# A change to a kernel

A Trainium2 kernel in Tile for eight cores. Each change is traced through the code before it is run; then its result is given, and at the end why.

## The inputs

From the reference program:

~~~python
D_MODEL = 1024
BATCH = 1
SEQ = 1024
DEPTH = 2
N_EVEN = (DEPTH + 1) // 2
N_ODD = DEPTH // 2
EPS = 1e-6
CONF_WIDTH = D_MODEL // 2
CONF_KERNEL = 31
LRU_WIDTH = D_MODEL // 2
LRU_HEADS = 8
LRU_HEAD_DIM = LRU_WIDTH // LRU_HEADS
LRU_CONV = 4
LRU_C = 8.0
AB_IN = 2 * CONF_WIDTH + 2 * LRU_WIDTH
AB_OUT = CONF_WIDTH + LRU_WIDTH
ML_HEADS = 8
ML_V_DIM = D_MODEL
ML_HEAD_V = ML_V_DIM // ML_HEADS
ML_HEAD_QK = ML_HEAD_V // 2
ML_QK_DIM = ML_HEADS * ML_HEAD_QK
ML_CHUNK = 64
ML_IN = 2 * ML_QK_DIM + 2 * ML_V_DIM + 2 * ML_HEADS
D_FF = int(math.ceil(8 * D_MODEL / 3 / 256)) * 256
kernel_name = 'hybrid_conformer_rglru_mlstm_block'
_drawn_inputs = setup_float32
def setup_float32(seed: int = 0) -> dict:
    key = jax.random.key(0)
    ks = iter(jax.random.split(key, 40))
    def nrm(shape, scale):
        return jax.random.normal(next(ks), shape, jnp.float32) * scale
    def gain(shape):
        return 1.0 + nrm(shape, 0.05)
    lam_u = jax.random.uniform(next(ks), (N_EVEN, LRU_WIDTH), jnp.float32, minval=0.9, maxval=0.999)
    lam_base = lam_u ** (1.0 / LRU_C)
    lru_lambda = jnp.log(lam_base) - jnp.log1p(-lam_base)
    ml_b_in = nrm((N_ODD, ML_IN), 0.02)
    f_bias = jnp.linspace(3.0, 6.0, ML_HEADS, dtype=jnp.float32) + nrm((N_ODD, ML_HEADS), 0.1)
    ml_b_in = ml_b_in.at[:, ML_IN - ML_HEADS:].set(f_bias)
    return {
        'x': nrm((BATCH, SEQ, D_MODEL), 1.0),
        'pre_mix_g': gain((DEPTH, D_MODEL)),
        'post_mix_g': gain((DEPTH, D_MODEL)),
        'pre_ffn_g': gain((DEPTH, D_MODEL)),
        'post_ffn_g': gain((DEPTH, D_MODEL)),
        'ab_w_in': nrm((N_EVEN, D_MODEL, AB_IN), D_MODEL ** -0.5),
        'ab_b_in': nrm((N_EVEN, AB_IN), 0.02),
        'conf_conv_w': nrm((N_EVEN, CONF_KERNEL, CONF_WIDTH), CONF_KERNEL ** -0.5),
        'conf_conv_b': nrm((N_EVEN, CONF_WIDTH), 0.02),
        'conf_ln_g': gain((N_EVEN, CONF_WIDTH)),
        'conf_ln_b': nrm((N_EVEN, CONF_WIDTH), 0.02),
        'lru_conv_w': nrm((N_EVEN, LRU_CONV, LRU_WIDTH), LRU_CONV ** -0.5),
        'lru_conv_b': nrm((N_EVEN, LRU_WIDTH), 0.02),
        'lru_w_a': nrm((N_EVEN, LRU_HEADS, LRU_HEAD_DIM, LRU_HEAD_DIM), LRU_HEAD_DIM ** -0.5),
        'lru_b_a': nrm((N_EVEN, LRU_HEADS, LRU_HEAD_DIM), 0.02),
        'lru_w_x': nrm((N_EVEN, LRU_HEADS, LRU_HEAD_DIM, LRU_HEAD_DIM), LRU_HEAD_DIM ** -0.5),
        'lru_b_x': nrm((N_EVEN, LRU_HEADS, LRU_HEAD_DIM), 0.02),
        'lru_lambda': lru_lambda,
        'ab_w_out': nrm((N_EVEN, AB_OUT, D_MODEL), AB_OUT ** -0.5),
        'ml_w_in': nrm((N_ODD, D_MODEL, ML_IN), D_MODEL ** -0.5),
        'ml_b_in': ml_b_in,
        'ml_head_g': gain((N_ODD, ML_V_DIM)),
        'ml_w_out': nrm((N_ODD, ML_V_DIM, D_MODEL), ML_V_DIM ** -0.5),
        'ffn_w_gate': nrm((DEPTH, D_MODEL, D_FF), D_MODEL ** -0.5),
        'ffn_w_up': nrm((DEPTH, D_MODEL, D_FF), D_MODEL ** -0.5),
        'ffn_w_down': nrm((DEPTH, D_FF, D_MODEL), D_FF ** -0.5),
    }
def setup_float32(seed=0):
    import zlib
    import numpy as np
    out = dict(_drawn_inputs(seed))
    spreads = {}
    factors = {'lru_b_a': 8.0, 'lru_b_x': 8.0}
    for name, (base, spread) in spreads.items():
        noise = np.random.default_rng([zlib.crc32(name.encode()), seed]).standard_normal(out[name].shape)
        drawn = base * np.exp(spread * noise) if base else spread * noise
        out[name] = __import__('jax').numpy.asarray(drawn.astype(out[name].dtype))
    for name, factor in factors.items():
        out[name] = (out[name] * factor).astype(out[name].dtype)
    return out
def setup_inputs():
    return {k: jnp.asarray(v).astype(jnp.bfloat16) for k, v in setup_float32(0).items()}
~~~

## The kernel

This version passes the check below.

~~~python
from concourse import mybir
import concourse.bass as bass
BF = mybir.dt.bfloat16
F32 = mybir.dt.float32
AF = mybir.ActivationFunctionType
OP = mybir.AluOpType
GROUPS = [list(range(8))]
EPS = 1e-6
D = 1024
NF = 22
HALO = 32
TK = 128 + HALO
def input_shard_spec():
    return {}
def kernel(tc, ins, outs):
    nc = tc.nc
    import contextlib
    with contextlib.ExitStack() as es:
        _build(tc, nc, ins, outs[0], es)
class _InOrder:
    def __init__(self, tc, eng):
        self._tc, self._eng = tc, eng
    def __getattr__(self, name):
        f = getattr(self._eng, name)
        def call(*a, **k):
            return self._tc.keep_in_program_order(f(*a, **k))
        return call
def _build(tc, nc, ins, out, es):
    cp = es.enter_context(tc.sbuf_pool(name="const", bufs=1))
    ws = es.enter_context(tc.sbuf_pool(name="wstream", bufs=12))
    sp = es.enter_context(tc.sbuf_pool(name="work", bufs=1))
    pA_cm = tc.sbuf_pool(name="phA", bufs=1)
    pA = pA_cm.__enter__()
    pb = es.enter_context(tc.psum_pool(name="pb", bufs=6))
    po = es.enter_context(tc.psum_pool(name="po", bufs=1))
    V, S, G, T, SY = (_InOrder(tc, e) for e in (nc.vector, nc.scalar, nc.gpsimd, nc.tensor, nc.sync))
    def bank(name, shape=(128, 512), dt=F32):
        return pb.tile(list(shape), dt, name=name, tag="b")
    def obanks(name):
        return [po.tile([128, 512], F32, name=f"{name}{n}", tag=f"o{n}") for n in range(2)]
    chain = []
    dflt = [4]
    def wdma(out_, in_, depth=None):
        depth = depth or dflt[0]
        ins_ = SY.dma_start(out=out_, in_=in_)
        if len(chain) >= depth:
            tc.add_manual_dep(ins_.ins, chain[-depth].ins.name,
                              mybir.DependencyInfo(mybir.DependencyClass.Sync, mybir.DependencyReason.DATA),
                              reason="throttle")
        chain.append(ins_)
    def wtile(name, shape=(128, 8, 512)):
        return ws.tile(list(shape), BF, name=name, tag="w")
    wab = ins["ab_w_in"][0]
    x = ins["x"]
    xm = sp.tile([128, D], BF, name="xm")
    xh = pA.tile([HALO, D], BF, name="xh")
    w_rec = wtile("w_rec")
    w_cf = [wtile(f"w_cf{p}") for p in range(2)]
    w_gin = wtile("w_gin")
    diag = [wtile(f"diag{b}", (128, 4, 128, 8)) for b in range(4)]
    def col_load(dst, c0, n, k0=0, k1=8):
        wdma(dst, wab[k0 * 128:k1 * 128, c0:c0 + n].rearrange("(k p) c -> p k c", p=128), depth=3)
    col_load(w_rec[:, 0:4, 0:256], 1536, 256, 0, 4)
    pid = nc.sync.partition_id()
    SY.dma_start(out=xm[:], in_=x[0, bass.ds(pid * 128, 128), :])
    SY.dma_start(out=xh[:], in_=x[0, bass.ds(((pid + 7) % 8) * 128 + 128 - HALO, HALO), :])
    col_load(w_rec[:, 4:8, 0:256], 1536, 256, 4, 8)
    col_load(w_rec[:, :, 256:512], 1536 + 256, 256)
    SB = cp.tile([128, 128], BF, name="SB")
    SR = cp.tile([128, 512], BF, name="SR")
    SB2 = cp.tile([128, 128], BF, name="SB2")
    V.memset(SB[:], 0.0)
    V.memset(SB2[:], 0.0)
    V.memset(SR[:], 0.0)
    O_AB, O_LC, O_BA, O_BX, O_CC, O_Q, O_IF = 0, 16, 20, 24, 128, 132, 136
    stgB = cp.tile([36, 128], BF, name="stgB")
    stgC = cp.tile([32, 128], BF, name="stgC")
    R_LW, R_PM, R_LAM = 0, 16, 32
    R_G, R_B, R_PF, R_HG = 0, 4, 8, 24
    for r0, n, src in (
            (R_PM, 16, ins["pre_mix_g"][:, :].rearrange("l (k p) -> (l k) p", p=128)),
            (R_LAM, 4, ins["lru_lambda"][0, :].rearrange("(b c) -> b c", c=128)),
            (R_LW, 16, ins["lru_conv_w"][0].rearrange("j (b c) -> (j b) c", c=128))):
        S.dma_start(out=stgB[r0:r0 + n, :], in_=src)
    for r0, n, src in (
            (O_AB, 16, ins["ab_b_in"][0, :].rearrange("(b c) -> b c", c=128)),
            (O_LC, 4, ins["lru_conv_b"][0, :].rearrange("(b c) -> b c", c=128)),
            (O_BA, 4, ins["lru_b_a"][0].rearrange("(b q) e -> b (q e)", q=2)),
            (O_BX, 4, ins["lru_b_x"][0].rearrange("(b q) e -> b (q e)", q=2))):
        S.dma_start(out=SB[r0:r0 + n, :], in_=src)
    identf = cp.tile([128, 128], F32, name="identf")
    G.memset(identf[:], 1.0)
    G.affine_select(out=identf[:], in_=identf[:], compare_op=OP.is_equal, fill=0.0, base=0,
                    pattern=[[-1, 128]], channel_multiplier=1)
    stgA = cp.tile([124, 128], BF, name="stgA")
    G.dma_start(out=stgA[:], in_=ins["conf_conv_w"][0].rearrange("j (b c) -> (j b) c", c=128))
    Z = cp.tile([128, 2, 8, 8], F32, name="Z")
    G.memset(Z[:], 1.0)
    for a in range(2):
        G.affine_select(out=Z[:, a], in_=Z[:, a], compare_op=OP.is_equal, fill=0.0, base=-a,
                        pattern=[[1, 8], [-1, 8]], channel_multiplier=0)
    o512 = cp.tile([128, 128], BF, name="o512")
    V.memset(o512[:], 1.0 / 512)
    wz = cp.tile([128, 512], BF, name="wz")
    V.memset(wz[:], 0.0)
    ones1 = cp.tile([1, 8], BF, name="ones1")
    V.memset(ones1[:], 1.0)
    warmed = []
    def warm(n, cols=512):
        warmed.append(1)
        w = bank(f"warm{len(warmed)}")
        for _ in range(n):
            T.matmul(w[:, 0:cols], lhsT=o512[:], rhs=wz[:, 0:cols], start=True, stop=True)
    warm(5)
    for b in range(4):
        V.memset(diag[b][:, 3, 0, 7:8], 0.0)
    wa_bd = pA.tile([128, 2, 4, 128], BF, name="wa_bd")
    V.memset(wa_bd[:], 0.0)
    ident = cp.tile([128, 128], BF, name="ident")
    V.tensor_copy(ident[:], identf[:])
    mhalf = cp.tile([128, 1], F32, name="mhalf")
    V.memset(mhalf[:], -0.5)
    identE = pA.tile([128, 128, 8], BF, name="identE")
    V.tensor_copy(identE[:], ident[:].unsqueeze(2).to_broadcast([128, 128, 8]))
    taps = cp.tile([128, 4, 32], BF, name="taps")
    V.memset(taps[:, :, 31:32], 0.0)
    onesf = cp.tile([128, 128], F32, name="onesf")
    V.memset(onesf[:], 1.0)
    for j, nm in enumerate(("lru_w_a", "lru_w_x")):
        for q in range(2):
            G.dma_start(out=wa_bd[64 * q:64 * q + 64, j, :, 64 * q:64 * q + 64],
                        in_=ins[nm][0].rearrange("(b q) d e -> q d b e", q=2)[q])
    actj = cp.tile([1, 2], F32, name="actj")
    def act_table(fn):
        S.activation(actj[:, 0:1], ones1[:, 0:1], fn)
    act_table(AF.Softplus)
    for c0, o in ((0, 0), (512, 256)):
        col_load(w_cf[0][:, :, o:o + 256], c0, 256)
    oh = cp.tile([128, 2, 8], F32, name="oh")
    SY.dma_start(out=oh[:], in_=Z[:, :, bass.ds(pid, 1), :].rearrange("p a o t -> p (a o) t"))
    hcol = cp.tile([8, 1], F32, name="hcol")
    with nc.allow_non_contiguous_dma(reason="one column"):
        SY.dma_start(out=hcol[:], in_=identf[0:8, bass.ds(pid, 1)])
    for c0, o in ((256, 0), (768, 256)):
        col_load(w_cf[1][:, :, o:o + 256], c0, 256)
    col_load(w_gin[:, :, 0:256], 1024, 256)
    col_load(w_gin[:, :, 256:512], 1024 + 256, 256)
    def load_sq(name, src):
        ts = []
        for k0 in (0, 4):
            t = wtile(f"{name}_{k0}", (128, 4, D))
            for kk in range(4):
                r0 = (k0 + kk) * 128
                wdma(t[:, kk, :], src[r0:r0 + 128, :])
            ts.append(t)
        return ts
    gbt = {}
    def load_gb(nm, l):
        t = sp.tile([128, D], BF, name=f"{nm}{l}", tag="gb", bufs=2)
        wdma(t[:], ins[nm][l:l + 1, :].to_broadcast([128, D]))
        gbt[nm, l] = t
    FC = [(i * 4, min(4, NF - i * 4)) for i in range(6)]
    def load_ffn(l):
        res = []
        for f0, n in FC:
            if f0:
                dflt[0] = 4
            ts = []
            for nm in ("ffn_w_gate", "ffn_w_up"):
                t = wtile(f"{nm}{l}_{f0}")
                for k0 in range(0, 8, 2):
                    wdma(t[:, k0:k0 + 2, 0:128 * n],
                         ins[nm][l, k0 * 128:(k0 + 2) * 128, f0 * 128:(f0 + n) * 128].rearrange("(k p) n -> p k n", p=128))
                ts.append(t)
            t = wtile(f"wd{l}_{f0}", (128, 4, D))
            for j0 in range(n):
                wdma(t[:, j0, :], ins["ffn_w_down"][l, (f0 + j0) * 128:(f0 + j0 + 1) * 128, :])
            ts.append(t)
            res.append(ts)
        return res
    ml = ins["ml_w_in"][0]
    def load_ml(name, c0):
        t = wtile(name)
        for k0 in range(0, 8, 2):
            wdma(t[:, k0:k0 + 2, :], ml[k0 * 128:(k0 + 2) * 128, c0:c0 + 512].rearrange("(k p) c -> p k c", p=128))
        return t
    w_o0 = load_sq("wo0", ins["ab_w_out"][0])
    load_gb("post_mix_g", 0)
    ffw0 = load_ffn(0)
    load_gb("post_ffn_g", 0)
    dflt[0] = 3
    w_ig = cp.tile([128, 8, 16], BF, name="w_ig")
    with nc.allow_non_contiguous_dma(reason="16 gate columns"):
        wdma(w_ig[:], ml[:, 3072:3088].rearrange("(k p) c -> p k c", p=128))
    w_k = load_ml("w_k", 512)
    w_v = [load_ml("w_v0", 1024), load_ml("w_v1", 1536)]
    w_q = load_ml("w_q", 0)
    w_og = [load_ml("w_og0", 2048), load_ml("w_og1", 2560)]
    w_o1 = load_sq("wo1", ins["ml_w_out"][0])
    load_gb("post_mix_g", 1)
    ffw1 = load_ffn(1)
    load_gb("post_ffn_g", 1)
    def rsq(ms0, ms1, name, p=128):
        t = sp.tile([128, 1], F32, name=name + "e", tag="rsqe", bufs=4)
        if ms1 is None:
            V.tensor_scalar(t[0:p], ms0, EPS, None, op0=OP.add)
        else:
            V.scalar_tensor_tensor(t[0:p], ms0, EPS, ms1, op0=OP.add, op1=OP.add)
        r = sp.tile([128, 1], F32, name=name + "r", tag="rsqr", bufs=4)
        G.tensor_tensor(out=r[0:p], in0=t[0:p], in1=mhalf[0:p], op=OP.pow)
        return r
    junkA = sp.tile([128, D], BF, name="junkA")
    junkD = sp.tile([128, 512], BF, name="junkD")
    junkV = pA.tile([128, 512], BF, name="junkV")
    pvB = bank("pvB", (128, 1024), BF)
    T.transpose(pvB[:, 0:36], stgB[:], ident[0:36, 0:36])
    vec = cp.tile([128, 36], F32, name="vec")
    V.tensor_copy(vec[:], pvB[:, 0:36])
    taps4 = cp.tile([128, 4, 4], BF, name="taps4")
    V.tensor_copy(taps4[:].rearrange("p b j -> p j b"), vec[:, R_LW:R_LW + 16].rearrange("p (j b) -> p j b", b=4))
    lam = cp.tile([128, 4], F32, name="lam")
    S.activation(lam[:], vec[:, R_LAM:R_LAM + 4], AF.Softplus, scale=-1.0)
    V.tensor_scalar(lam[:], lam[:], 2.0, None, op0=OP.mult)
    msm = sp.tile([128, 2], F32, name="msm")
    S.activation(junkA[:, 0:512], xm[:, 0:512], AF.Square, scale=1.0 / 32, accum_out=msm[:, 0:1])
    V.scalar_tensor_tensor(junkV[:], xm[:, 512:1024], 1.0 / D, xm[:, 512:1024], op0=OP.mult, op1=OP.mult,
                           accum_out=msm[:, 1:2])
    ce = sp.tile([128, 1], F32, name="ce0", tag="ce", bufs=2)
    V.scalar_tensor_tensor(ce[:], msm[:, 0:1], EPS, msm[:, 1:2], op0=OP.add, op1=OP.add)
    rm = sp.tile([128, 1], F32, name="rm")
    G.tensor_tensor(out=rm[:], in0=ce[:], in1=mhalf[:], op=OP.pow)
    msh = sp.tile([HALO, 1], F32, name="msh")
    S.activation(junkA[0:HALO, :], xh[:], AF.Square, scale=1.0 / 32, accum_out=msh[:])
    act_table(AF.Tanh)
    warm(3)
    pvA = bank("pvA", (128, 1024), BF)
    T.transpose(pvA[:, 0:124], stgA[:], ident[0:124, 0:124])
    V.tensor_scalar(taps[:, :, 0:31].rearrange("p b j -> p j b"), pvA[:, 0:124].rearrange("p (j b) -> p j b", b=4),
                    0.5, None, op0=OP.mult)
    rh = rsq(msh[:], None, "rh", HALO)
    warm(5)
    xbm = pA.tile([128, D], BF, name="xbm")
    V.tensor_scalar(xbm[:], xm[:], rm[:], None, op0=OP.mult)
    xbh = pA.tile([HALO, D], BF, name="xbh")
    V.tensor_scalar(xbh[:], xh[:], rh[0:HALO], None, op0=OP.mult)
    xT = pA.tile([128, 8, TK], BF, name="xT")
    ptm = [bank(f"ptm{n}", (128, 4, 128), BF) for n in range(2)]
    pth_ = bank("pth_", (128, 8, HALO), BF)
    for k in range(8):
        T.transpose(ptm[k // 4][:, k % 4, :], xbm[:, k * 128:(k + 1) * 128], ident[:])
    for k in range(8):
        T.transpose(pth_[:, k, :], xbh[:, k * 128:(k + 1) * 128], ident[0:HALO, 0:HALO])
    V.tensor_mul(xT[:, 0:4, HALO:TK], ptm[0][:], vec[:, R_PM:R_PM + 4].unsqueeze(2).to_broadcast([128, 4, 128]))
    for k in range(4, 8):
        S.activation(xT[:, k, HALO:TK], ptm[1][:, k - 4, :], AF.Copy, scale=vec[:, R_PM + k:R_PM + k + 1])
    V.tensor_mul(xT[:, :, 0:HALO], pth_[:], vec[:, R_PM:R_PM + 8].unsqueeze(2).to_broadcast([128, 8, HALO]))
    G.dma_start(out=SB2[0:4, :], in_=ins["conf_conv_b"][0, :].rearrange("(b c) -> b c", c=128))
    G.dma_start(out=SB2[4:8, :], in_=ins["ml_b_in"][0, 0:512].rearrange("(b c) -> b c", c=128))
    G.dma_start(out=SB2[8:9, 0:16], in_=ins["ml_b_in"][:, 3072:3088])
    G.dma_start(out=SR[0:5, :], in_=ins["ml_b_in"][0, 512:3072].rearrange("(b c) -> b c", c=512))
    for r0, n, src in (
            (R_G, 4, ins["conf_ln_g"][0, :].rearrange("(b c) -> b c", c=128)),
            (R_B, 4, ins["conf_ln_b"][0, :].rearrange("(b c) -> b c", c=128)),
            (R_PF, 16, ins["pre_ffn_g"][:, :].rearrange("l (k p) -> (l k) p", p=128)),
            (R_HG, 8, ins["ml_head_g"][0, :].rearrange("(b c) -> b c", c=128))):
        G.dma_start(out=stgC[r0:r0 + n, :], in_=src)
    dg4 = pA.tile([128, 4, 128, 4], BF, name="dg4")
    for b in range(4):
        V.tensor_mul(dg4[:, b], identE[:, :, 0:4], taps4[:, b, :].unsqueeze(1).to_broadcast([128, 128, 4]))
    def build_diag(b, jgs):
        for jg in jgs:
            V.tensor_mul(diag[b][:, jg], identE[:],
                         taps[:, b, 8 * jg:8 * jg + 8].unsqueeze(1).to_broadcast([128, 128, 8]))
    def bias(ps, r, n):
        T.matmul(ps, lhsT=(SB if r < 128 else SB2)[:], rhs=ident[:, r % 128:r % 128 + 1].to_broadcast([128, n]),
                 start=True, stop=False)
    def bias_row(ps, r):
        T.matmul(ps, lhsT=ident[:, r:r + 1].to_broadcast([128, 128]), rhs=SR[:], start=True, stop=False)
    def proj(ps, lo, hi, w, c0, boff):
        bias(ps, boff, hi - lo)
        for k in range(8):
            T.matmul(ps, lhsT=w[:, k, c0:c0 + 128], rhs=xT[:, k, lo:hi], start=False, stop=(k == 7))
    m0 = cp.tile([128, 1], F32, name="m0")
    recT = pA.tile([128, 4, TK], BF, name="recT")
    for p in range(2):
        ps = bank(f"psrec{p}", (128, 2, TK))
        for q in range(2):
            proj(ps[:, q, :], 0, TK, w_rec, 256 * p + 128 * q, O_AB + 12 + 2 * p + q)
        S.activation(recT[:, 2 * p:2 * p + 2, :], ps[:], AF.Copy)
        build_diag(0, [2 * p])
        if p == 0:
            V.tensor_scalar(m0[:], oh[:, 0, 0:1], -1.0, 1.0, op0=OP.mult, op1=OP.add)
        V.tensor_scalar(recT[:, 2 * p:2 * p + 2, 0:HALO], recT[:, 2 * p:2 * p + 2, 0:HALO], m0[:], None, op0=OP.mult)
        build_diag(0, [2 * p + 1])
    psX = bank("psX", (128, 4, 128))
    for b in range(4):
        bias(psX[:, b, :], O_LC + b, 128)
        for j in range(4):
            T.matmul(psX[:, b, :], lhsT=dg4[:, b, :, j], rhs=recT[:, b, HALO - 3 + j:HALO - 3 + j + 128],
                     start=False, stop=(j == 3))
    xr = pA.tile([128, 4, 128], BF, name="xr")
    S.activation(xr[:], psX[:], AF.Copy)
    build_diag(1, [0, 1])
    ycf = pA.tile([128, 4, TK], BF, name="ycf")
    def conf_g(p):
        psG = bank(f"psG{p}", (128, 2, TK))
        for q in range(2):
            proj(psG[:, q, :], 0, TK, w_cf[p], 256 + 128 * q, O_AB + 4 + 2 * p + q)
        th = pA.tile([128, 2, TK], F32, name=f"th{p}", tag="th", bufs=2)
        return psG, th
    def conf_v(p):
        psV = bank(f"psV{p}", (128, 2, TK))
        for q in range(2):
            proj(psV[:, q, :], 0, TK, w_cf[p], 128 * q, O_AB + 2 * p + q)
        return psV
    def conf_y(p, th, psV):
        V.scalar_tensor_tensor(ycf[:, 2 * p:2 * p + 2, :], th[:], 1.0, psV[:], op0=OP.add, op1=OP.mult)
        V.tensor_scalar(ycf[:, 2 * p:2 * p + 2, 0:HALO], ycf[:, 2 * p:2 * p + 2, 0:HALO], m0[:], None, op0=OP.mult)
    psG0, th0 = conf_g(0)
    S.activation(th0[:], psG0[:], AF.Tanh, scale=0.5)
    psR = bank("psR", (128, 4, 128))
    psI = bank("psI", (128, 4, 128))
    for ps, j, o in ((psR, 0, O_BA), (psI, 1, O_BX)):
        for b in range(4):
            bias(ps[:, b, :], o + b, 128)
            T.matmul(ps[:, b, :], lhsT=wa_bd[:, j, b, :], rhs=xr[:, b, :], start=False, stop=True)
    def lt(name):
        return pA.tile([128, 4, 128], F32, name=name, tag="lru", bufs=6)
    tr, sarg, ti, tp, av, sq = (lt(n) for n in ("tr", "sarg", "ti", "tp", "av", "sq"))
    S.activation(tr[:], psR[:], AF.Tanh, scale=0.5)
    V.scalar_tensor_tensor(sarg[:], tr[:], 1.0, lam[:].unsqueeze(2).to_broadcast([128, 4, 128]),
                           op0=OP.add, op1=OP.mult)
    psV0 = conf_v(0)
    S.activation(ti[:], psI[:], AF.Tanh, scale=0.5)
    S.activation(tp[:], sarg[:], AF.Tanh)
    S.activation(av[:], sarg[:], AF.Exp, scale=-2.0)
    conf_y(0, th0, psV0)
    build_diag(1, [2])
    p2 = lt("p2")
    V.scalar_tensor_tensor(p2[:], ti[:], 1.0, xr[:], op0=OP.add, op1=OP.mult)
    S.activation(sq[:], tp[:], AF.Sqrt)
    build_diag(1, [3])
    Pc = pA.tile([128, 4, 128], F32, name="Pc")
    for b in range(4):
        V.tensor_tensor_scan(Pc[:, b], av[:, b], onesf[:], 1.0, op0=OP.mult, op1=OP.mult)
    p1 = lt("p1")
    V.scalar_tensor_tensor(p1[:], av[:], 1.0, sq[:], op0=OP.add, op1=OP.mult)
    gx = pA.tile([128, 4, 128], F32, name="gx")
    V.scalar_tensor_tensor(gx[:], p1[:], 0.5, p2[:], op0=OP.mult, op1=OP.mult)
    hl = pA.tile([128, 4, 128], F32, name="hl")
    for b in range(4):
        V.tensor_tensor_scan(hl[:, b], av[:, b], gx[:, b], 0.0, op0=OP.mult, op1=OP.add)
    ch = sp.tile([128, 2, 4], F32, name="ch")
    V.tensor_copy(ch[:, 0, :], Pc[:, :, 127])
    V.tensor_copy(ch[:, 1, :], hl[:, :, 127])
    def allgather(dst, src):
        with tc.collective(replica_groups=GROUPS, shared_outs=[dst], sems=1) as cc:
            (r,) = cc.sems
            inc = cc.remote_dma_broadcast_einops(dst, src, remote_sem=r, repeat="R p f -> S p R f")
            cc.wait_inc(r, inc, acquire=[dst])
    def a2a(dst, src):
        with tc.collective(replica_groups=GROUPS, shared_outs=[dst], sems=1) as cc:
            (r,) = cc.sems
            inc = cc.remote_dma_broadcast_einops(dst, src, remote_sem=r, rearrange="R P S F -> S P R F")
            cc.wait_inc(r, inc, acquire=[dst])
    cR = sp.tile([128, 8, 8], F32, name="cR")
    allgather(cR[:], ch[:].rearrange("p a b -> p (a b)"))
    act_table(AF.Gelu_apprx_tanh)
    psG1, th1 = conf_g(1)
    psV1 = conf_v(1)
    S.activation(th1[:], psG1[:], AF.Tanh, scale=0.5)
    conf_y(1, th1, psV1)
    psC = bank("psC", (128, 4, 128))
    def conf_conv(b):
        bias(psC[:, b, :], O_CC + b, 128)
        for j in range(31):
            T.matmul(psC[:, b, :], lhsT=diag[b][:, j // 8, :, j % 8], rhs=ycf[:, b, HALO - 30 + j:HALO - 30 + j + 128],
                     start=False, stop=(j == 30))
    conf_conv(0)
    conf_conv(1)
    build_diag(2, range(4))
    psGi = bank("psGi", (128, 4, 128))
    for b in range(4):
        proj(psGi[:, b, :], HALO, TK, w_gin, 128 * b, O_AB + 8 + b)
    gel = pA.tile([128, 4, 128], F32, name="gel")
    S.activation(gel[:], psGi[:], AF.Gelu_apprx_tanh)
    yb = pA.tile([128, 4, 128], BF, name="yb")
    S.activation(yb[:, 0:2], psC[:, 0:2], AF.Copy)
    act_table(AF.Silu)
    build_diag(3, range(4))
    conf_conv(2)
    pvC = bank("pvC", (128, 1024), BF)
    T.transpose(pvC[:, 0:32], stgC[:], ident[0:32, 0:32])
    vec2 = cp.tile([128, 32], F32, name="vec2")
    conf_conv(3)
    V.tensor_copy(vec2[:], pvC[:, 0:32])
    cRv = cR[:].rearrange("p r (a b) -> p a b r", a=2)
    ca = sp.tile([128, 4, 8], F32, name="ca")
    V.tensor_copy(ca[:], cRv[:, 0])
    V.memset(ca[:, :, 0:1], 0.0)
    cb = sp.tile([128, 4, 8], F32, name="cb")
    V.tensor_copy(cb[:], cRv[:, 1])
    Hc = sp.tile([128, 4, 8], F32, name="Hc")
    V.tensor_tensor_scan(Hc[:].rearrange("p b r -> p (b r)"), ca[:].rearrange("p b r -> p (b r)"),
                         cb[:].rearrange("p b r -> p (b r)"), 0.0, op0=OP.mult, op1=OP.add)
    V.tensor_mul(Hc[:], Hc[:], oh[:, 1, :].unsqueeze(1).to_broadcast([128, 4, 8]))
    hin = sp.tile([128, 4], F32, name="hin")
    V.reduce_sum(hin[:], Hc[:], axis=mybir.AxisListType.X)
    yB = sp.tile([128, 4, 128], BF, name="yB")
    for b in range(4):
        V.scalar_tensor_tensor(hl[:, b], Pc[:, b], hin[:, b:b + 1], hl[:, b], op0=OP.mult, op1=OP.add)
    V.tensor_mul(yB[:], hl[:], gel[:])
    S.activation(yb[:, 2], psC[:, 2], AF.Copy)
    S.activation(yb[:, 3], psC[:, 3], AF.Copy)
    psmu = bank("psmu", (128, 256))
    for b in range(4):
        T.matmul(psmu[:, 0:128], lhsT=o512[:], rhs=yb[:, b, :], start=(b == 0), stop=(b == 3))
    yc = pA.tile([128, 4, 128], BF, name="yc")
    V.tensor_sub(yc[:], yb[:], psmu[:, 0:128].unsqueeze(1).to_broadcast([128, 4, 128]))
    ysq = pA.tile([128, 4, 128], BF, name="ysq")
    S.activation(ysq[:], yc[:], AF.Square)
    pso = obanks("pw0")
    for n in range(2):
        for k in range(4):
            T.matmul(pso[n][:], lhsT=yB[:, k, :], rhs=w_o0[1][:, k, 512 * n:512 * n + 512], start=(k == 0), stop=False)
    psv_ = bank("psv_", (128, 256))
    for b in range(4):
        T.matmul(psv_[:, 0:1], lhsT=ysq[:, b, :], rhs=o512[:, 0:1], start=(b == 0), stop=(b == 3))
    rl = rsq(psv_[:, 0:1], None, "rl")
    T.matmul(psv_[:, 128:256], lhsT=rl[:].to_broadcast([128, 128]), rhs=identf[:], start=True, stop=True)
    zn = pA.tile([128, 4, 128], F32, name="zn")
    yA = sp.tile([128, 4, 128], BF, name="yA")
    for p in range(2):
        V.tensor_mul(zn[:, 2 * p:2 * p + 2], yc[:, 2 * p:2 * p + 2],
                     psv_[:, 128:256].unsqueeze(1).to_broadcast([128, 2, 128]))
    for b in range(4):
        S.activation(yA[:, b], zn[:, b], AF.Silu, scale=vec2[:, R_G + b:R_G + b + 1], bias=vec2[:, R_B + b:R_B + b + 1])
    warm(5)
    for n in range(2):
        for k in range(4):
            T.matmul(pso[n][:], lhsT=yA[:, k, :], rhs=w_o0[0][:, k, 512 * n:512 * n + 512], start=False, stop=(k == 3))
    def stat(name):
        return sp.tile([128, 1], F32, name=name, tag="ms", bufs=24)
    def post_rsq(pso, g, name, tmp, mid0=lambda: None, mid1=lambda: None):
        ms = [stat(f"{name}ms{n}") for n in range(2)]
        for n in range(2):
            c = slice(512 * n, 512 * n + 512)
            S.activation(junkA[:, c], pso[n][:], AF.Square, scale=1.0 / 32, accum_out=ms[n][:])
            if n == 1:
                mid1()
                r = rsq(ms[0][:], ms[1][:], name)
            V.tensor_mul(tmp[n][:], pso[n][:], g[:, c])
            if n == 0:
                mid0()
        return r
    def post_norm_T(pso, res, g, ce, name, g2, table, nwarm=16):
        tmp = [sp.tile([128, 512], F32, name=f"{name}t{n}", tag="ptmp", bufs=2) for n in range(2)]
        A = [stat(f"{name}A{n}") for n in range(2)]
        B = [stat(f"{name}B{n}") for n in range(2)]
        def dotA(n):
            S.activation(junkA[:, 512 * n:512 * n + 512], tmp[n][:], AF.Square, scale=1.0 / 32, accum_out=A[n][:])
        def dotB(n):
            V.scalar_tensor_tensor(junkD[:], tmp[n][:], 2.0 / D, res[n], op0=OP.mult, op1=OP.mult, accum_out=B[n][:])
        r = post_rsq(pso, g, name, tmp, lambda: dotB(0), lambda: dotA(0))
        r2_, e1, e0, t1 = stat(name + "r2_"), stat(name + "e1"), stat(name + "e0"), stat(name + "t1")
        G.tensor_tensor(out=r2_[:], in0=r[:], in1=r[:], op=OP.mult)
        G.tensor_tensor(out=e1[:], in0=A[0][:], in1=r2_[:], op=OP.mult)
        G.tensor_tensor(out=e0[:], in0=B[0][:], in1=r[:], op=OP.mult)
        G.tensor_tensor(out=e1[:], in0=e1[:], in1=ce[:], op=OP.add)
        G.tensor_tensor(out=e0[:], in0=e0[:], in1=e1[:], op=OP.add)
        warm(nwarm)
        dotA(1)
        dotB(1)
        G.tensor_tensor(out=e1[:], in0=A[1][:], in1=r2_[:], op=OP.mult)
        G.tensor_tensor(out=e0[:], in0=e1[:], in1=e0[:], op=OP.add)
        V.tensor_scalar(t1[:], B[1][:], r[:], None, op0=OP.mult)
        cen = sp.tile([128, 1], F32, name=name + "ce", tag="ce", bufs=2)
        V.tensor_scalar(cen[:], t1[:], e0[:], EPS, op0=OP.add, op1=OP.max)
        rx = sp.tile([128, 1], F32, name=name + "rx", tag="rsqr", bufs=4)
        G.tensor_tensor(out=rx[:], in0=cen[:], in1=mhalf[:], op=OP.pow)
        xx = [sp.tile([128, 512], F32, name=f"{name}{n}", tag="xres", bufs=4) for n in range(2)]
        xb = [sp.tile([128, 512], BF, name=f"{name}b{n}", tag="xb", bufs=2) for n in range(2)]
        for n in range(2):
            V.scalar_tensor_tensor(xx[n][:], tmp[n][:], r[:], res[n], op0=OP.mult, op1=OP.add)
            if n == 0:
                S.activation(xb[n][:], xx[n][:], AF.Copy, scale=rx[:])
            else:
                V.tensor_scalar(xb[n][:], xx[n][:], rx[:], None, op0=OP.mult)
        xT_ = []
        for n in range(2):
            pt = bank(f"{name}pt{n}", (128, 4, 128), BF)
            for k in range(4):
                T.transpose(pt[:, k, :], xb[n][:, k * 128:(k + 1) * 128], ident[:])
            xnT = sp.tile([128, 4, 128], BF, name=f"{name}T{n}", tag="xnT", bufs=4)
            V.tensor_mul(xnT[:], pt[:], g2[:, 4 * n:4 * n + 4].unsqueeze(2).to_broadcast([128, 4, 128]))
            xT_.append(xnT)
        act_table(table)
        return xx, xT_, cen
    def ffn(xnT, w, l):
        pso = obanks(f"psd{l}")
        hts = []
        def down(cj, ms):
            f0j, nj = FC[cj]
            for m in ms:
                for j in range(nj):
                    T.matmul(pso[m][:], lhsT=hts[cj][:, j, :], rhs=w[cj][2][:, j, 512 * m:512 * m + 512],
                             start=(f0j + j == 0), stop=(f0j + j == NF - 1))
        for ci, (f0, n) in enumerate(FC):
            wg, wu, _ = w[ci]
            pg = bank(f"pg{l}_{ci}")
            pu = bank(f"pu{l}_{ci}")
            for ps, wt in ((pg, wg), (pu, wu)):
                for j in range(n):
                    for k in range(8):
                        T.matmul(ps[:, j * 128:(j + 1) * 128], lhsT=wt[:, k, j * 128:(j + 1) * 128],
                                 rhs=xnT[k // 4][:, k % 4, :], start=(k == 0), stop=(k == 7))
            sg = sp.tile([128, 512], F32, name=f"sg{l}_{ci}", tag="sg", bufs=2)
            S.activation(sg[:, 0:128 * n], pg[:, 0:128 * n], AF.Silu)
            hT = sp.tile([128, 4, 128], BF, name=f"hT{l}_{ci}", tag="hT", bufs=3)
            V.tensor_mul(hT[:, 0:n, :].rearrange("p a b -> p (a b)"), sg[:, 0:128 * n], pu[:, 0:128 * n])
            hts.append(hT)
            if ci > 0:
                down(ci - 1, (0, 1) if ci < len(FC) - 1 else (0,))
        down(len(FC) - 1, (0,))
        down(len(FC) - 2, (1,))
        down(len(FC) - 1, (1,))
        return pso
    x1, x1T, ce = post_norm_T(pso, [xm[:, 0:512], xm[:, 512:1024]], gbt["post_mix_g", 0], ce, "x1",
                              vec2[:, R_PF:R_PF + 8], AF.Silu)
    pso = ffn(x1T, ffw0, 0)
    x2, x2T, ce = post_norm_T(pso, [t[:] for t in x1], gbt["post_ffn_g", 0], ce, "x2",
                              vec[:, R_PM + 8:R_PM + 16], AF.Softplus)
    pA_cm.__exit__(None, None, None)
    pB = es.enter_context(tc.sbuf_pool(name="phB", bufs=1, reuse_waits="tile"))
    maskneg = pB.tile([128, 128], BF, name="maskneg")
    G.memset(maskneg[:], 0.0)
    G.affine_select(out=maskneg[:], in_=maskneg[:], compare_op=OP.is_ge, fill=-1e30, base=0,
                    pattern=[[1, 128]], channel_multiplier=-1)
    sel2 = pB.tile([8, 8, 64], F32, name="sel2")
    V.tensor_copy(sel2[:], identf[0:8, 0:8].unsqueeze(2).to_broadcast([8, 8, 64]))
    ohb = pB.tile([8, 64], F32, name="ohb")
    V.tensor_scalar(ohb[:], onesf[0:8, 0:64], hcol[:], None, op0=OP.mult)
    mm = pB.tile([8, 9], F32, name="mm")
    V.memset(mm[:], 0.0)
    vx = pB.tile([128, 8, 129], BF, name="vx")
    V.memset(vx[:, :, 128:129], 1.0)
    Cs = pB.tile([64, 8, 129], BF, name="Cs")
    V.memset(Cs[:, 0, :], 0.0)
    def x2k(k):
        return x2T[k // 4][:, k % 4, :]
    psg = bank("psg", (8, 2, 128))
    for a in range(2):
        T.matmul(psg[:, a, :], lhsT=SB2[:, 8 * a:8 * a + 8], rhs=ident[:, 8:9].to_broadcast([128, 128]),
                 start=True, stop=False)
        for k in range(8):
            T.matmul(psg[:, a, :], lhsT=w_ig[:, k, 8 * a:8 * a + 8], rhs=x2k(k), start=False, stop=(k == 7))
    def r8(name, n=128):
        return pB.tile([8, n], F32, name=name)
    spf, al = r8("spf"), r8("al")
    FW = pB.tile([8, 2, 128], F32, name="FW")
    Fl, Wl = FW[:, 0, :], FW[:, 1, :]
    S.activation(spf[:], psg[:, 1, :], AF.Softplus, scale=-1.0)
    V.tensor_tensor_scan(Fl, onesf[0:8, :], spf[:], 0.0, op0=OP.mult, op1=OP.subtract)
    V.tensor_sub(al[:], psg[:, 0, :], Fl)
    V.tensor_tensor_scan(Wl, al[:], al[:], -3e38, op0=OP.max, op1=OP.max)
    sR = pB.tile([8, 8, 2], F32, name="sR")
    sc2 = r8("sc2", 2)
    V.tensor_copy(sc2[:], FW[:, :, 127])
    allgather(sR[:], sc2[:])
    act_table(AF.Exp)
    psk = bank("psk")
    bias_row(psk[:], 0)
    for k in range(8):
        T.matmul(psk[:], lhsT=x2k(k), rhs=w_k[:, k, :], start=False, stop=(k == 7))
    kb = pB.tile([128, 512], BF, name="kb")
    S.activation(kb[:], psk[:], AF.Copy, scale=0.125)
    mid, dec = r8("mid", 8), r8("dec", 8)
    V.tensor_tensor_scan(mm[:, 1:9], sR[:, :, 1], sR[:, :, 0], 0.0, op0=OP.max, op1=OP.add)
    V.tensor_max(mid[:], mm[:, 0:8], sR[:, :, 1])
    j8 = r8("j8", 8)
    j8b = r8("j8b", 8)
    Bp, nmid = r8("Bp", 1), r8("nmid", 1)
    V.scalar_tensor_tensor(j8[:], mid[:], -1.0, oh[0:8, 0, :], op0=OP.mult, op1=OP.mult, accum_out=nmid[:])
    V.tensor_sub(dec[:], mm[:, 0:8], mid[:])
    V.scalar_tensor_tensor(j8b[:], mm[:, 0:8], 1.0, oh[0:8, 0, :], op0=OP.mult, op1=OP.mult, accum_out=Bp[:])
    negM, emr, iw = r8("negM"), r8("emr"), r8("iw")
    V.tensor_scalar(negM[:], Wl, Bp[:], -1.0, op0=OP.max, op1=OP.mult)
    V.tensor_sub(emr[:], negM[:], Fl)
    eg = r8("eg")
    S.activation(eg[:], al[:], AF.Exp, bias=nmid[:])
    S.activation(dec[:], dec[:], AF.Exp)
    S.activation(iw[:], negM[:], AF.Exp, bias=Bp[:])
    S.activation(emr[:], emr[:], AF.Exp)
    psm = bank("psm", (128, 512))
    ks = pB.tile([128, 8, 64], BF, name="ks")
    cols = pB.tile([128, 16], F32, name="cols")
    dcb = pB.tile([64, 8], F32, name="dcb")
    psM = obanks("psM")
    psT = bank("psT", (128, 4, 128), BF)
    kT = pB.tile([128, 4, 128], BF, name="kT")
    for n in range(2):
        psv = bank(f"psv{n}", (128, 4, 128))
        bias_row(psv[:].rearrange("p h v -> p (h v)"), 1 + n)
        for k in range(8):
            T.matmul(psv[:], lhsT=x2k(k), rhs=w_v[n][:, k, :], start=False, stop=(k == 7))
        S.activation(vx[:, 4 * n:4 * n + 4, 0:128], psv[:], AF.Copy)
        if n == 0:
            T.matmul(psm[:, 0:8], lhsT=eg[:], rhs=identf[0:8, 0:8], start=True, stop=True)
            T.matmul(psm[0:64, 24:32], lhsT=ohb[:], rhs=dec[:], start=True, stop=True)
            T.matmul(psm[:, 8:16], lhsT=emr[:], rhs=identf[0:8, 0:8], start=True, stop=True)
            T.matmul(psm[:, 16:24], lhsT=al[:], rhs=identf[0:8, 0:8], start=True, stop=True)
            V.tensor_mul(ks[:], kb[:].rearrange("p (h d) -> p h d", h=8), psm[:, 0:8].unsqueeze(2).to_broadcast([128, 8, 64]))
            V.tensor_copy(dcb[:], psm[0:64, 24:32])
            V.tensor_copy(cols[:], psm[:, 8:24])
    for hp in range(4):
        T.transpose(psT[:, hp, :], kb[:, 128 * hp:128 * hp + 128], ident[:])
    V.tensor_copy(kT[:], psT[:])
    for n in range(2):
        T.matmul(psM[n][:], lhsT=ident[:], rhs=maskneg[:].unsqueeze(1).to_broadcast([128, 4, 128]), start=True, stop=False)
    HU = [(0, 3), (3, 3), (6, 2)]
    Us = pB.tile([64, 8, 129], BF, name="Us")
    for gi, (h0, n) in enumerate(HU):
        psU = bank(f"psU{gi}", (64, n, 129))
        for h in range(n):
            T.matmul(psU[:, h, :], lhsT=ks[:, h0 + h, :], rhs=vx[:, h0 + h, :], start=True, stop=True)
        if gi == 1:
            S.activation(Us[:, h0:h0 + n, :], psU[:], AF.Copy)
        else:
            V.tensor_copy(Us[:, h0:h0 + n, :], psU[:])
    Ur = pB.tile([64, 8, 129], BF, name="Ur")
    a2a(Ur[:], Us[:])
    for h in range(8):
        T.matmul(psM[h // 4][:, 128 * (h % 4):128 * (h % 4) + 128], lhsT=identf[0:8, h:h + 1].to_broadcast([8, 128]),
                 rhs=negM[:], start=False, stop=(h % 4 == 3))
    psW = bank("psW", (128, 4, 128))
    for hp in range(4):
        T.matmul(psW[:, hp, :], lhsT=sel2[:, 2 * hp:2 * hp + 2, :].rearrange("k a c -> k (a c)"), rhs=iw[:],
                 start=True, stop=True)
    Dm = pB.tile([128, 8, 128], F32, name="Dm", tag="Dm")
    def decay(hs):
        for h in hs:
            S.activation(Dm[:, h, :], psM[h // 4][:, 128 * (h % 4):128 * (h % 4) + 128], AF.Exp, bias=cols[:, 8 + h:9 + h])
    decay(range(4))
    og = pB.tile([128, 8, 128], F32, name="og")
    pso_ = obanks("pso_")
    def oproj(n, ks_):
        for k in ks_:
            if k == 0:
                bias_row(pso_[n][:], 3 + n)
            T.matmul(pso_[n][:], lhsT=x2k(k), rhs=w_og[n][:, k, :], start=False, stop=(k == 7))
    psq = bank("psq", (128, 4, 128))
    for hp in range(4):
        bias(psq[:, hp, :], O_Q + hp, 128)
        for k in range(8):
            T.matmul(psq[:, hp, :], lhsT=w_q[:, k, 128 * hp:128 * hp + 128], rhs=x2k(k), start=False, stop=(k == 7))
    qT = pB.tile([128, 4, 128], BF, name="qT")
    Cf = pB.tile([64, 7, 129], F32, name="Cf")
    V.tensor_copy(Cs[:, 1, :], Ur[:, 0, :])
    for t in range(1, 7):
        V.scalar_tensor_tensor(Cf[:, t, :], Cf[:, t - 1, :] if t > 1 else Ur[:, 0, :], dcb[:, t:t + 1], Ur[:, t, :],
                               op0=OP.mult, op1=OP.add)
    S.activation(Cs[:, 2:5, :], Cf[:, 1:4, :], AF.Copy)
    decay(range(4, 6))
    S.activation(Cs[:, 5:8, :], Cf[:, 4:7, :], AF.Copy)
    CR = pB.tile([64, 8, 129], BF, name="CR")
    a2a(CR[:], Cs[:])
    S.activation(qT[:], psq[:], AF.Copy)
    oproj(0, range(3))
    pss = [bank(f"pss{q}", (128, 4, 128)) for q in range(2)]
    for i in range(4):
        for q in range(2):
            T.matmul(pss[q][:, i, :], lhsT=kT[64 * q:64 * q + 64, i, :], rhs=qT[64 * q:64 * q + 64, i, :], start=True, stop=True)
    decay(range(6, 8))
    qs = pB.tile([64, 8, 128], BF, name="qs")
    Pm = pB.tile([128, 8, 128], BF, name="Pm")
    for q in range(2):
        V.tensor_mul(qs[:, q::2, :], qT[64 * q:64 * q + 64], psW[64 * q:64 * q + 64])
    for q in range(2):
        V.tensor_mul(Pm[:, q::2, :], pss[q][:], Dm[:, q::2, :])
    oproj(0, range(3, 6))
    HG = [(0, 2), (2, 2), (4, 2), (6, 2)]
    psN = [bank(f"psN{gi}", (128, n, 129)) for gi, (h0, n) in enumerate(HG)]
    for gi, (h0, n) in enumerate(HG):
        for h in range(n):
            T.matmul(psN[gi][:, h, :], lhsT=Pm[:, h0 + h, :], rhs=vx[:, h0 + h, :], start=True, stop=False)
            T.matmul(psN[gi][:, h, :], lhsT=qs[:, h0 + h, :], rhs=CR[:, h0 + h, :], start=False, stop=True)
    oproj(0, range(6, 8))
    den = pB.tile([128, 8], F32, name="den")
    msn = pB.tile([128, 8], F32, name="msn")
    dn = pB.tile([128, 8], F32, name="dn")
    rn = pB.tile([128, 8], F32, name="rn")
    jn = pB.tile([128, 2, 128], F32, name="jn")
    hg = cp.tile([128, 8], F32, name="hg")
    V.tensor_scalar(hg[:], vec2[:, R_HG:R_HG + 8], 0.5, None, op0=OP.mult)
    def msq(gi):
        h0, n = HG[gi]
        if gi % 2 == 0:
            for h in range(n):
                S.activation(junkA[:, 0:128], psN[gi][:, h, 0:128], AF.Square, scale=128 ** -0.5,
                             accum_out=msn[:, h0 + h:h0 + h + 1])
        else:
            S.activation(jn[:, :n], psN[gi][:, :, 0:128], AF.Square, scale=128 ** -0.5)
            V.reduce_sum(msn[:, h0:h0 + n], jn[:, :n], axis=mybir.AxisListType.X)
        V.tensor_copy(den[:, h0:h0 + n], psN[gi][:, :, 128])
    def norm_half(n):
        c = slice(4 * n, 4 * n + 4)
        V.scalar_tensor_tensor(dn[:, c], den[:, c], -1.0, den[:, c], op0=OP.mult, op1=OP.max)
        V.tensor_max(dn[:, c], dn[:, c], cols[:, c])
        V.scalar_tensor_tensor(dn[:, c], dn[:, c], EPS, dn[:, c], op0=OP.mult, op1=OP.mult)
        V.tensor_add(dn[:, c], dn[:, c], msn[:, c])
        G.tensor_tensor(out=rn[:, c], in0=dn[:, c], in1=mhalf[:].to_broadcast([128, 4]), op=OP.pow)
    hn = pB.tile([128, 8, 128], F32, name="hn")
    hb = pB.tile([128, 8, 128], BF, name="hb")
    hTt = pB.tile([128, 8, 128], BF, name="hTt")
    pht = [bank(f"pht{n}", (128, 4, 128), BF) for n in range(2)]
    def normed(n):
        for h in range(4 * n, 4 * n + 4):
            if h % 4 < 2:
                S.activation(hn[:, h, :], psN[h // 2][:, h % 2, 0:128], AF.Copy, scale=rn[:, h:h + 1])
            else:
                V.tensor_scalar(hn[:, h, :], psN[h // 2][:, h % 2, 0:128], rn[:, h:h + 1], None, op0=OP.mult)
    def gated(n):
        c = slice(4 * n, 4 * n + 4)
        V.scalar_tensor_tensor(hb[:, c], og[:, c], 1.0, hn[:, c], op0=OP.add, op1=OP.mult)
        for i in range(4):
            T.transpose(pht[n][:, i, :], hb[:, 4 * n + i, :], ident[:])
        V.tensor_mul(hTt[:, c], pht[n][:], hg[:, c].unsqueeze(2).to_broadcast([128, 4, 128]))
    def gate_act(n):
        S.activation(og[:, 4 * n:4 * n + 4, :].rearrange("p h v -> p (h v)"), pso_[n][:], AF.Tanh, scale=0.5)
    for gi in range(4):
        msq(gi)
        if gi % 2:
            norm_half(gi // 2)
    gate_act(0)
    normed(0)
    oproj(1, range(6))
    gated(0)
    oproj(1, range(6, 8))
    normed(1)
    gate_act(1)
    warm(3)
    pso = obanks("pw1")
    for k in range(4):
        for n in range(2):
            T.matmul(pso[n][:], lhsT=hTt[:, k, :], rhs=w_o1[0][:, k, 512 * n:512 * n + 512], start=(k == 0), stop=False)
    gated(1)
    warm(2)
    for n in range(2):
        for k in range(4, 8):
            T.matmul(pso[n][:], lhsT=hTt[:, k, :], rhs=w_o1[1][:, k - 4, 512 * n:512 * n + 512], start=False, stop=(k == 7))
    x3, x3T, ce = post_norm_T(pso, [t[:] for t in x2], gbt["post_mix_g", 1], ce, "x3",
                              vec2[:, R_PF + 8:R_PF + 16], AF.Silu)
    pso = ffn(x3T, ffw1, 1)
    xo = sp.tile([128, D], BF, name="xo")
    tmp4 = [sp.tile([128, 512], F32, name=f"x4t{n}", tag="ptmp", bufs=2) for n in range(2)]
    r4 = post_rsq(pso, gbt["post_ffn_g", 1], "x4", tmp4)
    for n in range(2):
        V.scalar_tensor_tensor(xo[:, 512 * n:512 * n + 512], tmp4[n][:], r4[:], x3[n][:], op0=OP.mult, op1=OP.add)
    xG = pB.tile([128, 8, D], BF, name="xG")
    allgather(xG[:], xo[:])
    for r in range(8):
        SY.dma_start(out=out[0, r * 128:(r + 1) * 128, :], in_=xG[:, r, :])
~~~

## The check

Each version is built for the chip and then run in the instruction-level simulator with its race detector on. The run must end, and the outputs must be finite and agree with the reference within bounds. A version can fail by a data race, a semaphore race, a deadlock, NaN or inf, wrong values, a read of memory that it has not written, or a refusal by the build. The simulator fills memory that was never written with NaN and refuses most reads of bytes that still belong to an earlier tile. Tile gives a tile its slot at its first write; tiles of one tag take their slots in the order in which the code first writes them, while other ready work may be reordered; a deadlock over slots is found when the kernel is built.

## Change 1, to the kernel above

~~~diff
--- before.py
+++ after.py
@@ -1,5 +1,12 @@
 from concourse import mybir
 import concourse.bass as bass
+from concourse.kernels.custom_comms.operand import DstId, remote_transfer
+from concourse.libnrt import (
+    TRN2_NUM_CORES_PER_NODE,
+    PhysicalAddress,
+    get_dma_mask_from_physical,
+    logical_to_physical_core_id,
+)
 BF = mybir.dt.bfloat16
 F32 = mybir.dt.float32
 AF = mybir.ActivationFunctionType
@@ -17,6 +24,12 @@
     import contextlib
     with contextlib.ExitStack() as es:
         _build(tc, nc, ins, outs[0], es)
+def _route_to_rank0(arm):
+    rank = arm.logical % 8
+    dst = logical_to_physical_core_id(arm.logical - rank, arm.node_id_4, trn_type="TRN2")
+    src = int(arm) % TRN2_NUM_CORES_PER_NODE
+    assert dst // 8 == src // 8
+    return rank, PhysicalAddress.from_phys(dst), get_dma_mask_from_physical(src, dst)
 class _InOrder:
     def __init__(self, tc, eng):
         self._tc, self._eng = tc, eng
@@ -757,6 +770,19 @@
     for n in range(2):
         V.scalar_tensor_tensor(xo[:, 512 * n:512 * n + 512], tmp4[n][:], r4[:], x3[n][:], op0=OP.mult, op1=OP.add)
     xG = pB.tile([128, 8, D], BF, name="xG")
-    allgather(xG[:], xo[:])
+    with tc.collective(replica_groups=GROUPS, shared_outs=[xG[:]], sems=1) as cc:
+        (got,) = cc.sems
+        for arm in tc.SwitchCoreId([mybir.EngineType.Pool], n=2 * TRN2_NUM_CORES_PER_NODE):
+            rank, to, engines = _route_to_rank0(arm)
+            cc.remote_dma_fused([remote_transfer(
+                dst_ids=[DstId(rid=to.rid, pnc=to.pnc)], dma_engine_mask=engines, remote_sem=got.sem,
+                src=xo[:], dst=xG[:, rank, :])])
+            if rank == 0:
+                first = arm.logical
+                total = 0
+                for q in range(8):
+                    ph = logical_to_physical_core_id(first + q, arm.node_id_4, trn_type="TRN2")
+                    total += bin(get_dma_mask_from_physical(ph, int(arm) % TRN2_NUM_CORES_PER_NODE)).count("1")
+                cc.wait_inc(got, total, acquire=[xG[:]])
     for r in range(8):
         SY.dma_start(out=out[0, r * 128:(r + 1) * 128, :], in_=xG[:, r, :])
~~~

### Trace

1. The diff, hunk by hunk.
   - Imports: `DstId`, `remote_transfer`, `TRN2_NUM_CORES_PER_NODE`, `PhysicalAddress`, `get_dma_mask_from_physical`, `logical_to_physical_core_id`.
   - New helper `_route_to_rank0(arm)`: gives the rank within eight, the physical address of the group's first core, and a DMA engine mask.
   - Tail: `allgather(xG[:], xo[:])` goes. A `tc.collective` with one semaphore `got` replaces it, holding a Pool switch over core ids. Each arm sends `xo[:]` to `xG[:, rank, :]` on one destination, and only the rank 0 arm waits. No pool, tag, PSUM bank or tile shape changes; `xG` stays `[128, 8, 1024]` BF. The output loop is untouched.

2. Names. `allgather` is still defined and still used for `cR` and `sR`. The new names come from the import hunk. Inside the switch, `first`, `total`, `q` and `ph` are local values. `rank` is used for the slice and `r` for the output loop, so neither hides the other. No name fault is visible in the printed lines.

3. Destination arithmetic. For logical id 0, `rank = 0 % 8 = 0` and the destination is the physical id of logical 0. For logical id 3, `rank = 3`, and `arm.logical - rank = 0` gives the same destination. For logical id 7, `rank = 7` and again 0. So `dst_ids` holds one entry, and it is always the first core of the group. Slice indices 0, 3 and 7 lie inside the second dimension of 8. The eight slices are disjoint, each 1024 x 2 = 2048 bytes per partition on 128 partitions, which matches `xo` at `[128, D]` BF. No two senders overlap on the destination core.

4. Does the semaphore count match? The wait value is the sum, over the eight sources, of the set bits in `get_dma_mask_from_physical(ph, ...)`, with rank 0 as the second argument because that arm runs on rank 0. Each sender passes the mask from `get_dma_mask_from_physical(src, dst)` with the same pair. If every selected engine adds one, eight sends add exactly `total`. The Trainium skill's DMA page says participating engines each post a strongly ordered +1 after their data, which is the accounting used here. The increment rule of `remote_dma_fused` itself is not printed. The mask is computed alike on both sides, so no disagreement can be shown from these lines, and the whole sum must arrive before the wait passes.

5. Can a sender overwrite rank 0's memory before rank 0 has freed it? `xG` is named in `shared_outs`, the same argument the two helper functions use for their destinations. The ready signalling inside `tc.collective` is not printed. The new form keeps that declaration over the full `xG[:]`, so the printed change does not remove the protection. This leaves no shown race.

6. Is `xo` complete before it is sent? Both halves are written by `V.scalar_tensor_tensor(xo[:, 512 * n:512 * n + 512], ...)` for n = 0 and n = 1, columns 0-511 and 512-1023. The send reads `src=xo[:]`. The dependency is on a tile with tracked accesses, and the Pool operation that issues the transfer is within the traced region, so the read follows both writes. `xo` is not rewritten afterwards. Operand legality also holds: source and destination are both SBUF, with no PSUM access by a DMA.

7. Who writes `xG` on each core?
   - Rank 0: its own send writes slice 0, the send from rank 3 writes slice 3, and the send from rank 7 writes slice 7. All eight slices are written and `cc.wait_inc(got, total, acquire=[xG[:]])` holds until they have landed.
   - Rank 1: its arm sends to the group's first core, so it writes rank 0's slice 1. No arm names rank 1 as a destination. Its own `xG` receives nothing, and `if rank == 0:` skips the wait.
   - Rank 7: likewise, none of its eight slices is written by anybody.
   The removed call used `remote_dma_broadcast_einops` with `repeat="R p f -> S p R f"`, which filled all eight slices on every core.

8. Who reads `xG` on each core? The closing lines are `for r in range(8): SY.dma_start(out=out[0, r * 128:(r + 1) * 128, :], in_=xG[:, r, :])`. They stand outside the switch and under no rank condition. On rank 1, trip r = 0 reads slice 0, trip r = 4 reads slice 4, and trip r = 7 reads slice 7, all unwritten there. Could an earlier line have filled them? `xG` appears only in its `pB.tile` call, the collective and this loop, and no memset names it.

9. What stands in those bytes on ranks 1 to 7? `xG` belongs to `phB`, opened after `pA_cm.__exit__`, so its space can come from the released `phA` region, with old bytes of tiles such as `identE` or `gel`, or from space never used. It takes 16 KiB per partition. In the first case the simulator refuses bytes that still belong to an earlier tile; in the second they are unwritten and filled with NaN. Declaring `xG[:]` as shared output satisfies scheduling but moves no data on these cores.

10. Could a result taken only from rank 0 rescue this? Rank 0's output would be full and right. Yet the stores on the other seven cores still execute, and the check counts a read of unwritten memory as a failure on its own. Which core's output is compared is not printed. The bad read occurs at the first store on each of those cores, before any comparison.

11. Weighing. The route, slices and count give no demonstrated fault on rank 0. The fault of steps 7 to 9 is certain on every schedule: seven cores read an `xG` that nothing delivered. It precedes any NaN in a compared output, so the forecast is an invalid read, with NaN in the output as its near alternative.

Verdict before the run: it reads memory that it has not written, or goes out of bounds (chance of passing: 14 in 100).

### Result

The version read memory that it had not written, or went out of bounds.

~~~text
concourse.bass_interp.WorkerFailure: Worker process crashed during simulation: 6 (exit code 1), 7 (exit code 1)
Worker 6 raised RuntimeError: Attempt to read data for sbuf tensor xG_2459 (id: 277) accessed memory that's potentially conflicting with
- ysq_940 (line 433, id: 131)
- zn_962 (line 444, id: 134)
~~~

## Why change 1 failed

Another version passed the same check. Against the failing version:

~~~diff
--- before.py
+++ after.py
@@ -763,13 +763,14 @@
             T.matmul(pso[n][:], lhsT=hTt[:, k, :], rhs=w_o1[1][:, k - 4, 512 * n:512 * n + 512], start=False, stop=(k == 7))
     x3, x3T, ce = post_norm_T(pso, [t[:] for t in x2], gbt["post_mix_g", 1], ce, "x3",
                               vec2[:, R_PF + 8:R_PF + 16], AF.Silu)
+    xG = pB.tile([128, 8, D], BF, name="xG")
+    G.memset(xG[:], 0.0)
     pso = ffn(x3T, ffw1, 1)
     xo = sp.tile([128, D], BF, name="xo")
     tmp4 = [sp.tile([128, 512], F32, name=f"x4t{n}", tag="ptmp", bufs=2) for n in range(2)]
     r4 = post_rsq(pso, gbt["post_ffn_g", 1], "x4", tmp4)
     for n in range(2):
         V.scalar_tensor_tensor(xo[:, 512 * n:512 * n + 512], tmp4[n][:], r4[:], x3[n][:], op0=OP.mult, op1=OP.add)
-    xG = pB.tile([128, 8, D], BF, name="xG")
     with tc.collective(replica_groups=GROUPS, shared_outs=[xG[:]], sems=1) as cc:
         (got,) = cc.sems
         for arm in tc.SwitchCoreId([mybir.EngineType.Pool], n=2 * TRN2_NUM_CORES_PER_NODE):
~~~

Every arm sends to one place: `_route_to_rank0` computes `dst` from `arm.logical - rank`, so only the group's first core receives slices of `xG`. The removed `allgather(xG[:], xo[:])` pushed all eight slices to every core. On ranks 1 to 7 nothing writes `xG`, yet the closing loop, `SY.dma_start(out=out[0, r * 128:(r + 1) * 128, :], in_=xG[:, r, :])`, runs on every core. `xG` lies in `phB`, which takes space that `phA` released, so some of its bytes still belong to `ysq` and `zn`. Worker 6's read of `xG` is refused for exactly those two tiles. The deciding rule, that bytes of an earlier tile may not be read, comes from the stated check and the message.

In the passing version `G.memset(xG[:], 0.0)` is a local write, placed early, so every core owns defined bytes and rank 0's slices land over the zeros. It makes the read legal but delivers no data to ranks 1 to 7: these still store zeros to their `out`.

On a chip the read would raise nothing; ranks 1 to 7 would store leftover bytes. Whether that harms depends on whose `out` is used. The pass with zeros there suggests rank 0's alone counts, which no printed line states.

The trace in hindsight. Steps 7 to 9 decided it: no arm names ranks 1 to 7 as a destination, and the message confirms the old-tile branch of step 9, with `ysq` and `zn` rather than its examples `identE` and `gel`. Steps 1 and 7 are false about the wait. `cc.wait_inc` executes nothing and holds no engine: it makes this core's later reads and writes of `xG[:]` wait for the announced count. Nor does `if rank == 0:` free ranks 1 to 7 of it, since the stores stand after the join, where the largest count over the arms is awaited and the join pads the other arms up to it. That padding brings no bytes, so the forecast is untouched. Step 4 rested on the unprinted increment rule of `remote_dma_fused`, step 5 on unprinted ready signalling; the passing version keeps both and passes, which settles them for the simulator only. Step 10's doubt, which core's output is compared, is not settled: seven cores store zeros and the check still passes, which only makes rank 0's likely. No second fault was named.

To carry over. When an all-to-all gather becomes a gather to one core, list for every other core who writes the destination tile, and check whether the reads after the collective still run there without a rank condition.
